# A change to a kernel

A Trainium2 kernel in raw Bass. Each change is traced through the code before it is run; then its result is given, and at the end why.

## The inputs

From the reference program:

~~~python
D_MODEL = 1024
BATCH = 1
SEQ = 512
DEPTH = 2
GRID_W = 64
CTX_LEN = 256
N_MIXERS = 3
DN_ALPHA = (2 * DEPTH) ** 0.25
DN_BETA = (8 * DEPTH) ** -0.25
LN_EPS = 1e-5
RK_HEAD = 64
RK_HEADS = D_MODEL // RK_HEAD
RK_DECAY_LORA = 64
RK_ICLR_LORA = 64
RK_GATE_LORA = 128
RK_DECAY_SCALE = math.exp(-0.5)
RK_GN_EPS = 64e-5
POOL_WINDOWS = (2, 4, 8, 16)
POOL_GROUP = D_MODEL // len(POOL_WINDOWS)
GDN_HEAD = 128
GDN_HEADS = D_MODEL // GDN_HEAD
GDN_CONV = 4
GDN_CHUNK = 64
GDN_NORM_EPS = 1e-6
GDN_IN = 4 * D_MODEL + 4 * GDN_HEADS
D_FF = 2816
N_EXPERTS = 8
TOP_K = 2
D_FF_EXPERT = 1408
N_RWKV_LAYERS = len(range(0, DEPTH, N_MIXERS))
N_POOL_LAYERS = len(range(1, DEPTH, N_MIXERS))
N_GDN_LAYERS = len(range(2, DEPTH, N_MIXERS))
N_DENSE_LAYERS = len(range(0, DEPTH, 2))
N_MOE_LAYERS = len(range(1, DEPTH, 2))
DEPTH_2 = 1
HEAD_DIM = 64
MIX_WIDTH = D_MODEL
WIDTH_A = MIX_WIDTH // 2
WIDTH_B = MIX_WIDTH - WIDTH_A
N_HEADS_A = WIDTH_A // HEAD_DIM
CONV_WIDTH = 3
def setup_inputs(seed=0):
    out = dict(first_inputs(seed))
    for name, value in second_inputs(seed + 1).items():
        if name != "x":
            out[name + "_2"] = value
    return out
def setup_inputs(seed=0):
    import zlib
    import numpy as np
    out = dict(_drawn_inputs(seed))
    spreads = {}
    factors = {'ctx': 5.675,
     'c_ctx': 5.844,
     'rk_w1': 3.408,
     'rk_w2': 3.507,
     'rk_k_k': 6.218,
     'rk_lnx_g': 3.09,
     'rk_lnx_b': 8.0,
     'moe_router_b': 5.662,
     'norm1_g_2': 3.198,
     'q_norm_a_2': 8.0,
     'k_norm_a_2': 8.0,
     'q_norm_b_2': 8.0,
     'k_norm_b_2': 8.0,
     'lambda_q1_2': 3.799,
     'lambda_k1_2': 3.555,
     'lambda_q2_2': 4.277,
     'lambda_k2_2': 3.64,
     'conv_b_2': 5.056}
    for name, (base, spread) in spreads.items():
        noise = np.random.default_rng([zlib.crc32(name.encode()), seed]).standard_normal(out[name].shape)
        drawn = base * np.exp(spread * noise) if base else spread * noise
        out[name] = jnp.asarray(drawn.astype(out[name].dtype))
    for name, factor in factors.items():
        out[name] = (out[name] * factor).astype(out[name].dtype)
    return out
~~~

## The kernel

This version passes the check below. Parts that the changes do not touch are left out, as marked.

~~~python
from contextlib import ExitStack
import numpy as np
from concourse import mybir
from concourse.bass import AP, IndirectOffsetOnAxis, ds
F32 = mybir.dt.float32
I32 = mybir.dt.int32
F32R = mybir.dt.float32r
ALU = mybir.AluOpType
ACT = mybir.ActivationFunctionType
AX = mybir.AxisListType.X
P = 128
D = 1024
KT = D // P
SEQ = 512
# ... lines 15 to 20 left out
NE = 8
FE = 1408
ET = FE // P
TT = SEQ // P
# ... lines 25 to 37 left out
SLOTS = 3
SLOT = FT * P
# ... lines 40 to 58 left out
class Marks:
    def __init__(self, sem, names, first=0):
        self.sem, self.names, self.next, self.first = sem, list(names), 0, first
        assert len(set(self.names)) == len(self.names)
    def at(self, name, it=0):
        return it * len(self.names) + self.names.index(name) + (1 + self.first)
    def trips(self, it):
        return it * len(self.names) + self.first
    def begin(self, eng):
        eng.sem_inc(self.sem, self.first)
    def did(self, name):
        assert self.names[self.next % len(self.names)] == name, (name, self.names[self.next % len(self.names)])
        self.next += 1
        return self.sem, 1
class Ring:
    def __init__(self, nc, ctx):
        self.all = ctx.enter_context(nc.sbuf_tensor("w_ring", [P, SLOTS * SLOT], F32))
        self.buf = [self.all[:, s * SLOT:(s + 1) * SLOT] for s in range(SLOTS)]
        self.loaded = [ctx.enter_context(nc.semaphore(f"w_loaded{s}")) for s in range(SLOTS)]
        self.used = [ctx.enter_context(nc.semaphore(f"w_used{s}")) for s in range(SLOTS)]
        self.drained = [ctx.enter_context(nc.semaphore(f"ps_drained{s}")) for s in range(SLOTS)]
        self.rounded = [ctx.enter_context(nc.semaphore(f"w_rounded{s}")) for s in range(SLOTS)]
        self.split = [ctx.enter_context(nc.semaphore(f"w_split{s}")) for s in range(SLOTS)]
        self.splits = [0] * SLOTS
        self.fills = [0] * SLOTS
        self.drains = [0] * SLOTS
# ... lines 85 to 94 left out
    def __init__(self, nc, ctx, ring, name, width):
        self.nc, self.ring, self.width = nc, ring, width
        hi, lo = (ctx.enter_context(nc.sbuf_tensor(f"sb_{q}_{name}", [P, SLOTS, width], F32R)) for q in ("hi", "lo"))
        self.hi, self.lo = ([t[:, s, :] for s in range(SLOTS)] for t in (hi, lo))
    def leading(self, act, s, trip):
        act.wait_ge(self.ring.loaded[s], (self.ring.fills[s] + trip + 1) * 16)
        self.nc.scalar.activation(self.hi[s], self.ring.buf[s][:, 0:self.width], ACT.Copy).then_inc(
            self.ring.rounded[s], 1)
    def rest(self, dve, s, trip):
        dve.wait_ge(self.ring.rounded[s], self.ring.splits[s] + trip + 1)
        w = self.ring.buf[s][:, 0:self.width]
        self.nc.vector.tensor_tensor(self.lo[s], w, self.hi[s].bitcast(F32), ALU.subtract).then_inc(self.ring.split[s], 1)
# ... lines 107 to 131 left out
    def __init__(self, kernel, ctx, name, up=FT):
        self.nc, self.ring, self.name, self.UP = kernel.nc, kernel.ring, name, up
        self.hi, self.lo = ([ctx.enter_context(self.nc.sbuf_tensor(f"sb_{q}_{name}{i}", [P, 2 * KT * P], F32R)) for i in range(2)]
                            for q in ("hi", "lo"))
        self.w_hi, self.w_lo, self.half, self.x_hi, self.x_lo = (
            kernel.sem(f"{name}_{q}") for q in ("weights_leading", "weights_rest", "half_used", "hidden_leading", "hidden_rest"))
# ... lines 138 to 143 left out
    def leading(self, act, item):
        n, at, width = self.where(item)
        before = item - 2
        if 0 <= before:
            if before >= self.UP and (before - self.UP) % 2 == 0:
                act.wait_ge(self.half, (before - self.UP) // 2 + 1)
            else:
                self.chunk_used(act, self.where(before)[0])
        act.wait_ge(self.ring.loaded[n % SLOTS], (self.ring.fills[n % SLOTS] + n // SLOTS + 1) * 16)
        self.nc.scalar.activation(self.hi[item % 2][:, 0:width], self.ring.buf[n % SLOTS][:, at:at + width], ACT.Copy).then_inc(
            self.w_hi, 1)
    def rest(self, dve, item):
        n, at, width = self.where(item)
        dve.wait_ge(self.w_hi, item + 1)
        self.nc.vector.tensor_tensor(self.lo[item % 2][:, 0:width], self.ring.buf[n % SLOTS][:, at:at + width],
                                     self.hi[item % 2][:, 0:width].bitcast(F32), ALU.subtract).then_inc(self.w_lo, 1)
    def up(self, pe, ps, n, hi, lo, entered=None):
# ... lines 161 to 197 left out
class Entry:
    def __init__(self, kernel, ctx, name, src, own, gamma, beta, layer, scale, shift, SQ, R, H, HH=None, HL=None):
        self.k, self.nc, self.src, self.own, self.SQ, self.R, self.H, self.HH, self.HL = kernel, kernel.nc, src, own, SQ, R, H, HH, HL
        self.gamma, self.beta, self.center = gamma, beta, beta is not None
        self.by, self.plus = (kernel.mod[:, layer, at:at + KT, 0] for at in (scale, shift))
        self.cols = kernel.sb(ctx, name + "_cols", 2, KT)
        self.squares = range(KT if self.center else 5)
        center = self.center
        self.pe_m = kernel.marks(name + "_pe", ["mean"] * center + ["var"])
        self.pool_m = kernel.marks(name + "_pool", ["s45"] * center)
        self.act_m = kernel.marks(name + "_act", [f"q{k}" for k in self.squares] + ["root"] + [f"h{k}" for k in range(1, KT, 2)] * (HH is not None)
                                  + [f"x{k}" for k in range(KT)] * (center and HH is not None))
        self.dve_m = kernel.marks(name + "_dve", (["s01", "s23", "s03"] + [f"c{k}" for k in range(KT)] if center else
                                                  ["q7", "q6", "s67", "q5", "s57"]) + ["by"] + ["scaled"] * center + ["plus", "rec"]
                                  + [x for k in range(KT + 2) for x in [f"n{k}"] * (k < KT) + [f"h{k - 2}"] * (k >= 2 and k % 2 == 0)]
                                   * (HH is not None))
    def pool(self):
        if self.center:
            self.nc.gpsimd.tensor_tensor(self.SQ[:, 2, :], self.src[:, 4, :], self.src[:, 5, :], ALU.add).then_inc(
                *self.pool_m.did("s45"))
    def tensor(self, pe, idle=None):
        ps, src, SQ, mean = self.k.ps, self.src, self.SQ, self.k.con("mean")
# ... lines 220 to 222 left out
                    pe.wait_ge(self.pool_m.sem, self.pool_m.at("s45"))
                if x == 3:
                    pe.wait_ge(self.dve_m.sem, self.dve_m.at("s03"))
# ... lines 226 to 231 left out
            pe.wait_ge(self.dve_m.sem, self.dve_m.at("s57"))
# ... lines 233 to 236 left out
        S, dve_m, act_m = self.nc.scalar, self.dve_m, self.act_m
# ... lines 238 to 242 left out
        act.wait_ge(self.pe_m.sem, self.pe_m.at("var"))
# ... lines 244 to 246 left out
    def scalar(self, act, weights):
        S, dve_m, act_m = self.nc.scalar, self.dve_m, self.act_m
        self.scalar_sums(act, weights)
        for k in range(KT):
            act.wait_ge(dve_m.sem, dve_m.at(f"n{k}"))
            S.activation(self.HH[:, k, :], self.own[:, k, :], ACT.Identity, bias=self.cols[:, 1, k:k + 1],
                         scale=self.cols[:, 0, k:k + 1]).then_inc(self.k.s_hi, 1)
            if k % 2:
                S.activation(self.H[:, k, :], self.own[:, k, :], ACT.Identity, bias=self.cols[:, 1, k:k + 1],
                             scale=self.cols[:, 0, k:k + 1]).then_inc(*act_m.did(f"h{k}"))
        if self.center:
            for k in range(KT):
                S.activation(self.k.X[:, k, :], self.own[:, k, :], ACT.Identity, bias=self.beta[:, k:k + 1],
                             scale=self.gamma[:, k:k + 1]).then_inc(*act_m.did(f"x{k}"))
    def vector_sums(self, dve, weights):
        V, SQ, R, src, own, dve_m, act_m, ps = (self.nc.vector, self.SQ, self.R, self.src, self.own, self.dve_m, self.act_m, self.k.ps)
# ... lines 263 to 265 left out
            dve.wait_ge(dve_m.sem, dve_m.at("s23"))
            V.tensor_tensor(SQ[:, 0, :], SQ[:, 0, :], SQ[:, 1, :], ALU.add).then_inc(*dve_m.did("s03"))
            dve.wait_ge(self.pe_m.sem, self.pe_m.at("mean"))
# ... lines 269 to 284 left out
        dve.wait_ge(act_m.sem, act_m.at("root"))
        V.reciprocal(R[:, :], R[:, :]).then_inc(*dve_m.did("rec"))
        dve.wait_ge(dve_m.sem, dve_m.at("rec"))
    def vector(self, dve, weights):
        V, R, src, own, dve_m, act_m = self.nc.vector, self.R, self.src, self.own, self.dve_m, self.act_m
        self.vector_sums(dve, weights)
        def whole(k):
            if k % 2:
                dve.wait_ge(act_m.sem, act_m.at(f"h{k}"))
            else:
                dve.wait_ge(self.k.s_hi, self.k.parted + k + 1)
# ... lines 296 to 298 left out
            V.tensor_tensor(self.HL[:, k, :], self.H[:, k, :], self.HH[:, k, :].bitcast(F32), ALU.subtract).then_inc(self.k.s_lo, 1)
        for k in range(KT + 2):
            if k < KT:
# ... lines 302 to 307 stand in the diff
def over_chunks(eng, n, body):
    trips = n // SLOTS
# ... lines 310 to 321 left out
def project(pe, ring, ps, n, m_tiles, k_tiles, moving, width=BANK, between=None):
# ... lines 323 to 332 left out
class Kernel:
    def __init__(self, nc, A):
        self.nc, self.A = nc, A
        self.ctx = ExitStack()
        self.held = []
    def sb(self, ctx, name, *shape):
        return ctx.enter_context(self.nc.sbuf_tensor("sb_" + name, [P, *shape], F32))
    def right(self, ctx, name):
        return ctx.enter_context(self.nc.sbuf_tensor("sb_" + name, [P, KT, SEQ], F32, side="right"))
    def before(self, name, *shape):
        with self.nc.sbuf_tensor(f"sb_{name}", [P, *shape], F32) as early:
            pass
        return early
    def shared(self, ctx, name, *shape):
        with self.nc.sbuf_tensor(f"sb_{name}", [P, *shape], F32) as whole:
            pass
        return whole, ctx.enter_context(self.nc.sbuf_tensor(f"sb_{name}_rest", [P, *shape], F32R))
    def marks(self, name, names, first=0):
        return Marks(self.sem(name), names, first)
    def sem(self, name):
        sem = self.nc.alloc_semaphore(name=name)
        self.held.append(sem)
        return sem
# ... lines 356 to 359 left out
    def col(self, name, i=0, n=1):
        a = COLS[name][0] + i
        return self.par[:, a:a + n]
    def con(self, name, i=0, n=P):
        a = CONST[name][0] + i
        return self.cst[:, a:a + n] if a < KEPT else self.masks[:, a - KEPT:a - KEPT + n]
    def keep_warm(self, pe, bank, products):
        for _ in range(products):
            pe.matmul(self.ps[:, bank, :], self.con("ones"), self.cst[:, 0:BANK], start=True, stop=True)
# ... lines 369 to 375 left out
            self.mod = self.sb(ctx, "mod", 3, 48, 2)
            self.tiny = self.sb(ctx, "tiny", 8)
            self.cs = self.sb(ctx, "c_silu", 3, KT, 2)
            self.ps = ctx.enter_context(nc.psum_tensor("ps", [P, 8, BANK], F32))
# ... lines 380 to 413 left out
        nc, A, ring, ps, mod = self.nc, self.A, self.ring, self.ps, self.mod
        S, V, G = nc.scalar, nc.vector, nc.gpsimd
        NR, NADA = KT // 2, 8
        R = SEQ // GRID_W
# ... lines 418 to 422 left out
        dve_m = self.marks("mix_dve", [f"{q}{k}" for q in ("xw", "xa", "xk", "xv") for k in range(KT)] + ["xr"])
        pe_m = self.marks("mix_pe", [f"{q}{k}" for q in ("w", "a") for k in range(KT)] + ["g"])
        act_m = self.marks("mix_act", ["w", "a", "g"])
        pool_m = self.marks("mix_pool", ["xg"])
# ... lines 427 to 653 left out
        nc, A, ring, ps = self.nc, self.A, self.ring, self.ps
        V, S, G = nc.vector, nc.scalar, nc.gpsimd
# ... lines 656 to 868 left out
                            pool.wait_ge(f_pe.sem, f_pe.at("norm", p))
# ... lines 870 to 951 left out
                            pe.wait_ge(o_act.sem, o_act.at("root", p - 2))
# ... lines 953 to 961 left out
                                    pe.wait_ge(f_act.sem, f_act.at("root", p + 2))
# ... lines 963 to 997 left out
                        def at(d):
                            return slice(chunk_at(n, d), chunk_at(n, d) + CH)
# ... lines 1000 to 1006 left out
                                pe.wait_ge(f_pool.sem, f_pool.at("R", p))
# ... lines 1008 to 1161 left out
                            act.wait_ge(o_pe.sem, o_pe.at("var", p))
# ... lines 1163 to 1221 left out
                                    dve.wait_ge(f_pool.sem, f_pool.at("R", p - 1))
# ... lines 1223 to 1227 left out
                            dve.wait_ge(f_act.sem, f_act.at("root", p))
# ... lines 1229 to 1239 left out
                            dve.wait_ge(o_pe.sem, o_pe.at("mean", p))
                            return V.tensor_tensor(YS[:, 1, :], YS[:, 0, :], ps[:, 6, :], ALU.subtract)
                        lo, hi = OUT_CUTS[int(x[3])]
                        dve.wait_ge(o_act.sem, o_act.at("root", p))
# ... lines 1244 to 1295 left out
    def residual(self, name, src, n, m_tiles, k_tiles, moving, layer, gate, alpha, load_x=None, parts=False):
        with ExitStack() as st:
            split = None
            if parts:
                split = Split(self.nc, st, self.ring, name, m_tiles * k_tiles * P)
                split.whole = [moving(k) for k in range(k_tiles)]
                split.x_hi, split.x_lo = (st.enter_context(self.nc.sbuf_tensor(f"sb_{name}_{q}", [P, k_tiles, SEQ], F32R))
# ... lines 1303 to 1309 left out
    def residual_block(self, name, src, n, m_tiles, k_tiles, moving, layer, gate, alpha, load_x, split):
        nc, ring, ps, X = self.nc, self.ring, self.ps, self.X
        T = X if alpha is None else self.T
        V = nc.vector
# ... lines 1314 to 1316 left out
        with nc.Block() as block:
            @block.sync
            def _(sp):
                if load_x is not None:
                    sp.dma_start(X[:, :, :], load_x).then_inc(s_x, 16)
                if split:
                    for c in range(SLOTS, n):
                        sp.wait_ge(ring.used[c % SLOTS], ring.used_at(c % SLOTS, c // SLOTS - 1))
                        sp.dma_start(ring.buf[c % SLOTS][:, 0:width], src[c]).then_inc(ring.loaded[c % SLOTS], 16)
                else:
                    load_chunks(sp, ring, src, n, width)
            @block.tensor
            def _(pe):
                if split:
                    self.keep_warm(pe, 5, 4)
                    split.project(pe, ps, n, m_tiles, k_tiles, lambda k: split.x_hi[:, k, :], lambda k: split.x_lo[:, k, :],
                                  (self.s_lo, self.parted))
                else:
                    project(pe, ring, ps, n, m_tiles, k_tiles, moving)
                if name == "wout":
                    self.keep_warm(pe, 6, 2)
# ... lines 1338 to 1354 left out
            def _(dve):
                if split:
                    for k in range(k_tiles):
                        dve.wait_ge(self.s_hi, self.parted + k + 1)
                        V.tensor_tensor(split.x_lo[:, k, :], split.whole[k], split.x_hi[:, k, :].bitcast(F32),
                                        ALU.subtract).then_inc(self.s_lo, 1)
# ... lines 1361 to 1364 left out
                def body(s, trip, c):
# ... lines 1366 to 1368 left out
                    for m in range(m_tiles):
                        t = T[:, ds(c * m_tiles + m, 1), :].rearrange("p a n -> p (a n)")
                        g = self.mod[:, layer, ds(c * m_tiles + (gate + m), 1), 0:1].rearrange("p a b -> p (a b)")
                        last = V.scalar_tensor_tensor(out=t, in0=ps[:, 2 * s + m, :], scalar=g, in1=t,
# ... lines 1373 to 1462 stand in the diff
        nc, A, ring, ps, H, X, mod = self.nc, self.A, self.ring, self.ps, self.H, self.X, self.mod
        S, V = nc.scalar, nc.vector
# ... lines 1465 to 1471 left out
        with ExitStack() as st:
            HID, REST = self.shared(st, "hid", FT, SEQ)
            G, ACC = self.sb(st, "silu", SLOTS, SEQ), self.sb(st, "ada_acc", 2, BANK)
            AW = [H[:, 4 * i:4 * i + 4, :].rearrange("p k n -> p (k n)") for i in range(2)]
# ... lines 1476 to 1480 left out
            def ada_scale(dve, j):
                if j >= 2:
                    dve.wait_ge(s_asum, j - 1)
                for kt in range(KT):
                    if kt % 4 == 0:
                        dve.wait_ge(s_aw[kt // 4], 16 * (j + 1))
                    w, scale = AW[kt // 4][:, kt % 4 * BANK:kt % 4 * BANK + BANK], self.cs[:, 1 + j // 12, kt, 0:1]
# ... lines 1488 to 1501 left out
            def ada_add(dve, j):
                layer, at = 1 + j // 12, 4 * (j % 12)
# ... lines 1504 to 1507 left out
            FEAT = st.enter_context(nc.sbuf_tensor("sb_ffn_features", [P, 2 * KT, SEQ], F32R))
            HH, HL = FEAT[:, 0:KT, :], FEAT[:, KT:2 * KT, :]
# ... lines 1510 to 1535 left out
                def _(pool):
                    enter.pool()
                    with pool.Fori(0, ITEMS + 2) as i:
                        pool.dma_start(self.A["x_rows"][ds(i * P, P), :], self.A["zeros"][:, 0:D]).then_inc(s_zero, 16)
                    with pool.Fori(NE, ITEMS) as i:
                        pool.dma_start(self.A["y_rows"][ds(i * P, P), :], self.A["zeros"][:, 0:D]).then_inc(s_zero, 16)
                    pool.wait_ge(s_zero, 16 * (ITEMS + 2 + ITEMS - NE))
# ... lines 1543 to 1611 left out
        self.T = self.right(self.t, "t_again")
    def pool(self):
        nc, ring, ps, X, T = self.nc, self.ring, self.ps, self.X, self.T
        V, S = nc.vector, nc.scalar
        R, WIDE = SEQ // GRID_W, GRID_W + 2 * PADW
# ... lines 1617 to 1620 left out
        dve_m = self.marks("pool_dve", [f"n{k}" for k in order] + [x for g in groups for x in
                                                                  [f"s{g}.{i}" for i in range(g + 1)] + [f"mean{g}", f"pooled{g}"]] + ["gps"])
        act_m = self.marks("pool_act", [f"h{k}" for k in order] + [f"x{k}" for k in order])
        Q = self.B0
        with ExitStack() as st:
# ... lines 1626 to 1633 left out
            with nc.Block() as block:
                @block.sync
                def _(sp):
                    sp.dma_start(ring.buf[0][:, 0:2048], self.A["w_pool"]).then_inc(s_w, 16)
                @block.gpsimd
                def _(pool):
                    enter.pool()
                    for at in (0, PADW + GRID_W):
                        nc.gpsimd.memset(pad[:, :, :, at:at + PADW], 0.0).then_inc(s_zero, 1)
# ... lines 1643 to 1669 left out
                def _(dve):
# ... lines 1671 to 1676 left out
                    for g in groups:
# ... lines 1678 to 1694 left out
                        last.then_inc(*dve_m.did(f"mean{g}"))
# ... lines 1696 to 1700 left out
                    V.tensor_tensor(gps[:, :], self.col("pscale", 0, 8), self.mod[:, 1, 16:24, 0], ALU.mult).then_inc(
                        *dve_m.did("gps"))
                    mine("gps")
                    dve.wait_ge(s_a, KT)
                    for x, m in enumerate(order):
# ... lines 1706 to 1712 stand in the diff
            self.items = st.enter_context(self.nc.sbuf_tensor("sb_items", [P, ITEMS + 2], I32))
            self.gates = self.sb(st, "gates", TT, 2)
            self.experts()
            self.collect()
        self.norm("ln11", self.T, self.col("lng", 24, 8), self.col("lnb", 24, 8), 1, 8, 0)
    def token_rows(self, buf, t):
        return buf[:, 2 * t:2 * t + 2, :].rearrange("p a n -> p (a n)")
    def experts(self):
        nc, A, ring, ps, H = self.nc, self.A, self.ring, self.ps, self.H
# ... lines 1722 to 1733 stand in the diff
        assert ROUND % SLOTS == 0 and KT * 2 * HCOL == SLOT and ET * YCOL == SLOT
        HTB = (3, 4, 3)
# ... lines 1736 to 1744 left out
        pe_m = trip_marks("moe_pe", [f"up{c}" for c in range(5)] + ["t0", "up5", "up6", "t1", "up7", "t2", "x0", "x1"]
                          + [f"down{j}" for j in range(DOWN)])
        act_m = trip_marks("moe_act", [f"silu{c}" for c in range(5)] + ["t0", "silu5", "silu6", "t1", "silu7", "t2", "x0", "x1"]
                           + [f"y{j}" for j in range(DOWN)])
        dve_m = trip_marks("moe_dve", [f"hid{c}" for c in range(5)] + ["t0", "hid5", "hid6", "t1", "hid7", "t2", "x0", "x1"])
        pool_m = trip_marks("moe_pool", ["y_written"])
        s_picked, s_first_hi, s_first_t = self.sem("moe_first_turned"), self.sem("moe_first_rounded"), self.sem("moe_first_copied")
        mark_of = [f"up{c}" if c < UP else f"down{c - UP}" for c in range(ROUND)]
        with ExitStack() as st:
            def parted(name, *shape):
                return (st.enter_context(nc.sbuf_tensor(f"sb_{name}_{q}", [P, *shape], F32R)) for q in ("hi", "lo"))
# ... lines 1756 to 1762 stand in the diff
            cmp, eq = (YO[:, i * spare:(i + 1) * spare].rearrange("p (t a b) -> p t a b", t=TT, a=NE) for i in range(2))
            pick = YO[:, 2 * spare:2 * spare + TT * P].rearrange("p (t n) -> p t n", t=TT)
            rank, E, Z, mx, first, second, sel, row, tmp, tmp2, tmp3, tmp4, jump = (
                self.sb(st, n, TT, NE) for n in ("rank", "rexp", "rz", "rmx", "sel1", "sel2", "sel", "rrow", "rtmp", "rtmp2",
                                                 "rtmp3", "rtmp4", "rjump"))
            rowf = self.sb(st, "rowf", TT, 2)
            rw, rb, low = self.sb(st, "rw", KT * NE), self.sb(st, "rb", NE), G[:, 1, 0:NE * NE]
# ... lines 1770 to 1775 stand in the diff
            def slot_at(c, i):
                return c % SLOTS, i * TURN + c // SLOTS
            def raw_at(c, i):
                return c % RAW, i * (ROUND // RAW) + c // RAW
            with nc.Block() as block:
# ... lines 1781 to 1822 left out
                def _(pe):
# ... lines 1824 to 1828 left out
                    def turn_hidden(b, i):
                        pe.wait_ge(dve_m.sem, dve_m.at(f"hid{min(UP - 1, ((4 * b + 4) * P - 1) // HCOL)}", i))
                        for k in range(4 * b, min(4 * b + 4, ET)):
                            last = pe.transpose(ps[:, HTB[b], (k % 4) * P:(k % 4 + 1) * P], HR[:, k * P:(k + 1) * P],
                                                self.con("id"))
                        last.then_inc(*pe_m.did(f"t{b}"))
                    def three(out, x_hi, x_lo, w_hi, w_lo, first, end):
# ... lines 1836 to 1848 stand in the diff
                            n = 2 * t + g
                            if n >= 4:
                                pe.wait_ge(s_ht, n - 3)
                            for k in range(4):
# ... lines 1853 to 1858 stand in the diff
                            last = pe.matmul(ps[:, 7, t * NE:(t + 1) * NE], before[:, :] if u == t else self.con("ones"),
                                             sel[:, u, :], start=(u == 0), stop=(u == t))
                    for u in range(TT):
                        last = pe.matmul(ps[:, 7, TT * NE:(TT + 1) * NE], self.con("ones"), sel[:, u, :],
# ... lines 1863 to 1866 left out
                    pe.wait_ge(route.sem, route.at("pick"))
# ... lines 1868 to 1874 left out
                    pe.wait_ge(route.sem, route.at("items"))
# ... lines 1876 to 1914 left out
                def _(act):
                    def leading(c, i):
                        s, at = slot_at(c, i)
                        r, n = raw_at(c, i)
                        act.wait_ge(loaded[r], (n + 1) * 16)
                        S.activation(WH[:, s, :], raw[r], ACT.Copy).then_inc(rounded[s], 1)
# ... lines 1921 to 1927 stand in the diff
                    act.wait_ge(route.sem, route.at("shift"))
                    S.activation(E[:, :, :], Z[:, :, :], ACT.Exp).then_inc(s_exp, 1)
# ... lines 1930 to 1936 stand in the diff
                                     ACT.Copy).then_inc(s_first_hi, 1)
                    act.wait_ge(route.sem, route.at("items"))
                    n = count(act)
# ... lines 1940 to 1965 left out
                def _(dve):
# ... lines 1967 to 1969 left out
                    def rest(c, i, between=None):
                        s, at = slot_at(c, i)
                        dve.wait_ge(rounded[s], at + 1)
                        if between is not None:
                            rest_of(c, i, slice(0, SLOT // 2))
                            between()
                        rest_of(c, i, slice(SLOT // 2 if between is not None else 0, SLOT)).then_inc(parts[s], 1)
                    def x_rest(half):
                        b = ps[:, XB[half], :].rearrange("p (k n) -> p k n", n=P)
                        return V.tensor_tensor(XL[:, 4 * half:4 * half + 4, :], b, XH[:, 4 * half:4 * half + 4, :].bitcast(F32),
                                               ALU.subtract)
                    def mine(name):
# ... lines 1982 to 1991 stand in the diff
                    other = L[:, :, :].unsqueeze(2).broadcast_to(full)
                    own = L[:, :, :].unsqueeze(3).broadcast_to(full)
                    V.tensor_tensor(cmp[:, :, :, :], other, own, ALU.is_gt).then_inc(*did("gt"))
                    V.tensor_tensor(eq[:, :, :, :], other, own, ALU.is_equal).then_inc(*did("eq"))
                    mine("eq")
                    tie = low[:, :].rearrange("p (a b) -> p a b", b=NE).unsqueeze(1).broadcast_to(full)
                    V.tensor_tensor(eq[:, :, :, :], eq[:, :, :, :], tie, ALU.mult).then_inc(*did("eqlow"))
                    mine("eqlow")
                    V.tensor_tensor(cmp[:, :, :, :], cmp[:, :, :, :], eq[:, :, :, :], ALU.add).then_inc(*did("beats"))
                    mine("beats")
                    V.tensor_reduce(rank[:, :, :], cmp[:, :, :, :], AX, ALU.add).then_inc(*did("rank"))
                    mine("rank")
                    V.tensor_scalar(first[:, :, :], rank[:, :, :], 0.5, None, ALU.is_lt).then_inc(*did("first"))
                    V.tensor_scalar(sel[:, :, :], rank[:, :, :], 1.5, None, ALU.is_lt).then_inc(*did("sel"))
                    mine("sel")
                    V.tensor_tensor(second[:, :, :], sel[:, :, :], first[:, :, :], ALU.subtract).then_inc(*did("second"))
# ... lines 2008 to 2083 left out
                    with dve.Fori(0, n) as i:
# ... lines 2085 to 2102 left out
                        for c in range(UP + 1, ROUND):
                            rest((c + 2) % ROUND, i + (c + 2) // ROUND)
                @block.gpsimd
                def _(pool):
                    for m in (pe_m, act_m, dve_m, pool_m):
# ... lines 2108 to 2113 stand in the diff
                        for c in range(2):
                            nc.gpsimd.indirect_dma_start(
                                A["x_rows"], IndirectOffsetOnAxis(ap=self.row_at[:, t, c:c + 1], axis=0),
# ... lines 2117 to 2120 left out
                    with pool.Fori(0, n) as i:
# ... lines 2122 to 2127 left out
                        pool.sem_inc(*pool_m.did("y_written"))
    def collect(self):
        nc, A, ps, T, X = self.nc, self.A, self.ps, self.T, self.X
# ... lines 2131 to 2137 left out
            def _(pool):
                for t in range(TT):
                    for c, buf in enumerate((YA, YB)):
                        nc.gpsimd.indirect_dma_start(
                            self.token_rows(buf, t), None, A["y_rows"],
                            IndirectOffsetOnAxis(ap=self.row_at[:, t, c:c + 1], axis=0)).then_inc(s_in[t], 16)
            @block.scalar
            def _(act):
                S.activation(T[:, :, :], X[:, :, :], ACT.Copy, scale=ALPHA).then_inc(s_t, 1)
# ... lines 2147 to 2405 left out
                def _(sp):
                    for t in range(TT):
                        if t >= 2:
                            sp.wait_ge(dve_m.sem, dve_m.at(f"b{last_of(t - 2, 0)}.1"))
                        if t:
                            self.first_bias(sp, GT2[t % 2], s_g[t % 2], t, GW)
                    sp.wait_ge(pe_m.sem, pe_m.at(f"s{U - 1}"))
                    sp.wait_ge(dve_m.sem, dve_m.at(f"b{U - 1}.1"))
                    self.first_weights(sp, self.A["w_out"], 2 * KT * P)
# ... lines 2415 to 2619 left out
                def _(pe):
                    enter.tensor(pe)
                    for c in range(FT):
                        flow.up(pe, ps, c, lambda k: HH[:, k, :], lambda k: HL[:, k, :], (self.s_lo, self.parted))
                    for c in range(KT):
                        flow.down(pe, ps, c, hidden_hi, hidden_lo)
                @block.gpsimd
                def _(pool):
                    for q in (*cv, *hid):
                        pool.sem_inc(q, 1)
                    nc.gpsimd.memset(UP[:, :, :, :], 0.0).then_inc(s_z, 1)
# ... lines 2631 to 2823 left out
~~~

## The check

Each version is built for the chip and then run in the instruction-level simulator with its race detector on. The run must end, and the outputs must be finite and agree with the reference within bounds. A version can fail by a data race, a semaphore race, a deadlock, NaN or inf, wrong values, a read of memory that it has not written, or a refusal by the build. The simulator fills memory that was never written with NaN and refuses most reads of bytes that still belong to an earlier tile.

## Change 1, to the kernel above

~~~diff
--- before.py
+++ after.py
@@ -302,6 +302,65 @@
                 V.tensor_tensor(own[:, k, :], src[:, k, :], R[:, :], ALU.mult).then_inc(*dve_m.did(f"n{k}"))
             if k >= 2:
                 whole(k - 2)
+class Norm:
+    def __init__(self, kernel, src, gamma, beta, layer, scale, shift, SQ, R):
+        self.k, self.nc, self.src, self.gamma, self.beta, self.SQ, self.R = kernel, kernel.nc, src, gamma, beta, SQ, R
+        self.layer, self.scale, self.shift = layer, scale, shift
+        tiles = range(KT)
+        self.pe_m, self.act_m, self.dve_m, self.pool_m = (Marks(sem, names, at) for sem, names, at in zip(kernel.norm_sems, (
+            ["mean", "var"], [f"q{k}" for k in tiles] + ["root"] + [f"x{k}" for k in tiles],
+            ["s01", "s23", "s03"] + [f"c{k}" for k in tiles] + ["rec"] + [f"n{k}" for k in tiles] + [f"h{k}" for k in tiles],
+            ["s45"]), kernel.normed))
+        kernel.normed = [at + len(m.names) for at, m in zip(kernel.normed, (self.pe_m, self.act_m, self.dve_m, self.pool_m))]
+    def pool(self):
+        self.nc.gpsimd.tensor_tensor(self.SQ[:, 2, :], self.src[:, 4, :], self.src[:, 5, :], ALU.add).then_inc(
+            *self.pool_m.did("s45"))
+    def tensor(self, pe, idle):
+        ps, src, SQ, mean = self.k.ps, self.src, self.SQ, self.k.con("mean")
+        for x, part in enumerate((src[:, 6, :], src[:, 7, :], SQ[:, 2, :], SQ[:, 0, :])):
+            if x == 2:
+                pe.wait_ge(self.pool_m.sem, self.pool_m.at("s45"))
+            if x == 3:
+                pe.wait_ge(self.dve_m.sem, self.dve_m.at("s03"))
+            last = pe.matmul(ps[:, 6, :], mean, part, start=(x == 0), stop=(x == 3))
+        last.then_inc(*self.pe_m.did("mean"))
+        for k in range(KT):
+            pe.wait_ge(self.act_m.sem, self.act_m.at(f"q{k}"))
+            last = pe.matmul(ps[:, 7, :], mean, SQ[:, k, :], start=(k == 0), stop=(k == KT - 1))
+        last.then_inc(*self.pe_m.did("var"))
+        self.k.keep_warm(pe, 5, idle)
+    def scalar(self, act, weights):
+        S, src, dve_m, act_m = self.nc.scalar, self.src, self.dve_m, self.act_m
+        for k in range(KT):
+            act.wait_ge(dve_m.sem, dve_m.at(f"c{k}"))
+            S.activation(self.SQ[:, k, :], src[:, k, :], ACT.Square).then_inc(*act_m.did(f"q{k}"))
+        weights()
+        act.wait_ge(self.pe_m.sem, self.pe_m.at("var"))
+        S.activation(self.R[:, :], self.k.ps[:, 7, :], ACT.Sqrt, bias=self.k.tiny[:, 0:1]).then_inc(*act_m.did("root"))
+        for k in range(KT):
+            act.wait_ge(dve_m.sem, dve_m.at(f"n{k}"))
+            S.activation(self.k.X[:, k, :], src[:, k, :], ACT.Identity, bias=self.beta[:, k:k + 1],
+                         scale=self.gamma[:, k:k + 1]).then_inc(*act_m.did(f"x{k}"))
+    def vector(self, dve, weights):
+        V, src, SQ, R, ps, dve_m, act_m = self.nc.vector, self.src, self.SQ, self.R, self.k.ps, self.dve_m, self.act_m
+        for a, b in ((0, 1), (2, 3)):
+            V.tensor_tensor(SQ[:, a // 2, :], src[:, a, :], src[:, b, :], ALU.add).then_inc(*dve_m.did(f"s{a}{b}"))
+        dve.wait_ge(dve_m.sem, dve_m.at("s23"))
+        V.tensor_tensor(SQ[:, 0, :], SQ[:, 0, :], SQ[:, 1, :], ALU.add).then_inc(*dve_m.did("s03"))
+        dve.wait_ge(self.pe_m.sem, self.pe_m.at("mean"))
+        for k in range(KT):
+            V.tensor_tensor(src[:, k, :], src[:, k, :], ps[:, 6, :], ALU.subtract).then_inc(*dve_m.did(f"c{k}"))
+        weights()
+        dve.wait_ge(act_m.sem, act_m.at("root"))
+        V.reciprocal(R[:, :], R[:, :]).then_inc(*dve_m.did("rec"))
+        dve.wait_ge(dve_m.sem, dve_m.at("rec"))
+        for k in range(KT):
+            V.tensor_tensor(src[:, k, :], src[:, k, :], R[:, :], ALU.mult).then_inc(*dve_m.did(f"n{k}"))
+        mod = self.k.mod
+        for k in range(KT):
+            dve.wait_ge(act_m.sem, act_m.at(f"x{k}"))
+            V.tensor_scalar(self.k.H[:, k, :], self.k.X[:, k, :], mod[:, self.layer, self.scale + k, 0:1],
+                            mod[:, self.layer, self.shift + k, 0:1], ALU.mult, ALU.add).then_inc(*dve_m.did(f"h{k}"))
 def with_next(n, s, trip, c, f):
     if not isinstance(c, int) or c + 1 < n:
         f((s + 1) % SLOTS, trip + (s == SLOTS - 1))
@@ -1373,90 +1432,23 @@
                                                       op0=ALU.mult, op1=ALU.add)
                     last.then_inc(ring.drained[s], 1)
                 over_chunks(dve, n, body)
-    def norm(self, name, src, gamma, beta, layer, scale, shift, center=True):
-        nc, ps, X, H, mod = self.nc, self.ps, self.X, self.H, self.mod
-        V, S = nc.vector, nc.scalar
-        tiles = range(KT)
-        squares = tiles if center else range(5)
-        pe_m, act_m, dve_m, pool_m = (Marks(sem, names, at) for sem, names, at in zip(self.norm_sems, (
-            ["mean"] * center + ["var"], [f"q{k}" for k in squares] + ["root"] + [f"x{k}" for k in tiles] * center,
-            ["s01", "s23", "s03"] * center + [f"c{k}" for k in tiles] * center
-            + ["gs", "q7", "q6", "s67", "q5", "s57"] * (not center) + ["rec"] + [f"n{k}" for k in tiles] + [f"h{k}" for k in tiles],
-            ["s45"] * center), self.normed))
-        self.normed = [at + len(m.names) for at, m in zip(self.normed, (pe_m, act_m, dve_m, pool_m))]
+    def norm(self, name, src, gamma, beta, layer, scale, shift):
         with ExitStack() as st:
             SQ, R = self.sb(st, name + "sq", KT, SEQ), self.sb(st, name + "r", SEQ)
-            gs = self.sb(st, name + "gs", KT)
-            with nc.Block() as block:
-                if center:
-                    @block.gpsimd
-                    def _(pool):
-                        nc.gpsimd.tensor_tensor(SQ[:, 2, :], src[:, 4, :], src[:, 5, :], ALU.add).then_inc(*pool_m.did("s45"))
+            whole = Norm(self, src, gamma, beta, layer, scale, shift, SQ, R)
+            with self.nc.Block() as block:
+                @block.gpsimd
+                def _(pool):
+                    whole.pool()
                 @block.tensor
                 def _(pe):
-                    if center:
-                        for x, part in enumerate((src[:, 6, :], src[:, 7, :], SQ[:, 2, :], SQ[:, 0, :])):
-                            if x == 2:
-                                pe.wait_ge(pool_m.sem, pool_m.at("s45"))
-                            if x == 3:
-                                pe.wait_ge(dve_m.sem, dve_m.at("s03"))
-                            last = pe.matmul(ps[:, 6, :], self.con("mean"), part, start=(x == 0), stop=(x == 3))
-                        last.then_inc(*pe_m.did("mean"))
-                    for k in squares:
-                        pe.wait_ge(act_m.sem, act_m.at(f"q{k}"))
-                        last = pe.matmul(ps[:, 7, :], self.con("mean"), SQ[:, k, :], start=(k == 0), stop=(k == KT - 1))
-                    if not center:
-                        pe.wait_ge(dve_m.sem, dve_m.at("s57"))
-                        last = pe.matmul(ps[:, 7, :], self.con("mean"), SQ[:, 7, :], start=False, stop=True)
-                    last.then_inc(*pe_m.did("var"))
-                    self.keep_warm(pe, 5, 14)
+                    whole.tensor(pe, 14)
                 @block.scalar
                 def _(act):
-                    for k in squares:
-                        if center:
-                            act.wait_ge(dve_m.sem, dve_m.at(f"c{k}"))
-                        S.activation(SQ[:, k, :], src[:, k, :], ACT.Square).then_inc(*act_m.did(f"q{k}"))
-                    act.wait_ge(pe_m.sem, pe_m.at("var"))
-                    S.activation(R[:, :], ps[:, 7, :], ACT.Sqrt, bias=self.tiny[:, 0:1] if center else self.tiny[:, 2:3]).then_inc(
-                        *act_m.did("root"))
-                    if center:
-                        for k in tiles:
-                            act.wait_ge(dve_m.sem, dve_m.at(f"n{k}"))
-                            S.activation(X[:, k, :], src[:, k, :], ACT.Identity, bias=beta[:, k:k + 1],
-                                         scale=gamma[:, k:k + 1]).then_inc(*act_m.did(f"x{k}"))
+                    whole.scalar(act, lambda: None)
                 @block.vector
                 def _(dve):
-                    if center:
-                        for a, b in ((0, 1), (2, 3)):
-                            V.tensor_tensor(SQ[:, a // 2, :], src[:, a, :], src[:, b, :], ALU.add).then_inc(*dve_m.did(f"s{a}{b}"))
-                        dve.wait_ge(dve_m.sem, dve_m.at("s23"))
-                        V.tensor_tensor(SQ[:, 0, :], SQ[:, 0, :], SQ[:, 1, :], ALU.add).then_inc(*dve_m.did("s03"))
-                        dve.wait_ge(pe_m.sem, pe_m.at("mean"))
-                        for k in tiles:
-                            V.tensor_tensor(src[:, k, :], src[:, k, :], ps[:, 6, :], ALU.subtract).then_inc(
-                                *dve_m.did(f"c{k}"))
-                    else:
-                        V.tensor_tensor(gs[:, :], gamma, mod[:, layer, scale:scale + KT, 0], ALU.mult).then_inc(
-                            *dve_m.did("gs"))
-                        for k, total in ((7, None), (6, "s67"), (5, "s57")):
-                            V.tensor_tensor(SQ[:, k, :], src[:, k, :], src[:, k, :], ALU.mult).then_inc(*dve_m.did(f"q{k}"))
-                            if total:
-                                dve.wait_ge(dve_m.sem, dve_m.at(f"q{k}"))
-                                V.tensor_tensor(SQ[:, 7, :], SQ[:, 7, :], SQ[:, k, :], ALU.add).then_inc(*dve_m.did(total))
-                    dve.wait_ge(act_m.sem, act_m.at("root"))
-                    V.reciprocal(R[:, :], R[:, :]).then_inc(*dve_m.did("rec"))
-                    dve.wait_ge(dve_m.sem, dve_m.at("rec"))
-                    for k in tiles:
-                        dst = src if center else H
-                        V.tensor_tensor(dst[:, k, :], src[:, k, :], R[:, :], ALU.mult).then_inc(*dve_m.did(f"n{k}"))
-                    for k in tiles:
-                        if center:
-                            dve.wait_ge(act_m.sem, act_m.at(f"x{k}"))
-                        else:
-                            dve.wait_ge(dve_m.sem, dve_m.at(f"n{k}"))
-                        V.tensor_scalar(H[:, k, :], X[:, k, :] if center else H[:, k, :],
-                                        mod[:, layer, scale + k, 0:1] if center else gs[:, k:k + 1],
-                                        mod[:, layer, shift + k, 0:1], ALU.mult, ALU.add).then_inc(*dve_m.did(f"h{k}"))
+                    whole.vector(dve, lambda: None)
     def rwkv_out(self):
         self.residual("wo", self.A["w_o"], 4, 2, KT, lambda k: self.B0[:, k, :], 0, 16, ALPHA, load_x=self.A["xT"], parts=True)
     def ffn(self):
@@ -1706,7 +1698,6 @@
                         dve.wait_ge(s_pe, x + 1)
                         V.scalar_tensor_tensor(out=T[:, m, :], in0=ps[:, m, :], scalar=gps[:, m:m + 1], in1=T[:, m, :],
                                                op0=ALU.mult, op1=ALU.add)
-        self.norm("ln10", T, self.col("lng", 16, 8), self.col("lnb", 16, 8), 1, 32, 24)
     def moe(self):
         with ExitStack() as st:
             self.row_at = st.enter_context(self.nc.sbuf_tensor("sb_row_at", [P, TT, 2], I32))
@@ -1722,12 +1713,12 @@
         HT, EXTRA = self.T, ITEMS - NE
         s_rc, s_l, s_pre, s_tr, s_ht, s_spread = (self.sem(q) for q in (
             "router_in", "logits", "prefix", "h_turned", "h_rows", "rows_spread"))
-        route = self.marks("router_dve", ["number", "lg", "gt", "eq", "eqlow", "beats", "rank", "first", "sel", "second", "max", "shift",
+        route = self.marks("router_dve", ["number", "flat", "lg", "gt", "eq", "eqlow", "beats", "rank", "first", "sel", "second", "max", "shift",
                                           "pre", "cnt", "pick", "gtc", "nt", "excl", "start", "fixed", "end", "total", "ge",
                                           "past", "of", "held", "capped", "items", "later", "later128", "base", "over", "row", "jump",
                                           "moved", "ra0", "ra1", "rb0", "rb1", "rows",
                                           "num", "den", "rec", "gate", "ga0", "ga1", "gb0", "gates"])
-        s_exp, s_number = self.sem("router_exp"), self.sem("row_numbers")
+        s_exp, s_number, s_lt = self.sem("router_exp"), self.sem("row_numbers"), self.sem("logits_turned")
         V, S = nc.vector, nc.scalar
         UP, DOWN = FE // HCOL, D // YCOL
         ROUND = UP + DOWN
@@ -1756,7 +1747,10 @@
             XI = self.sb(st, "x_in", D)
             G, HR = self.sb(st, "esilu", 2, HCOL), self.sb(st, "hid_rows", FE)
             YO = self.sb(st, "y_rows_out", D)
-            (XH, XL), (HH, HL), (WH, WL) = parted("x_feat", KT, P), parted("hid_feat", 12, P), parted("moe_w", SLOTS, SLOT)
+            (XH, XL), (HH, HL) = parted("x_feat", KT, P), parted("hid_feat", 12, P)
+            SQ = self.before("moe_squares", KT + 1, SEQ)
+            WL, WH = parted("moe_w", SLOTS, SLOT)
+            whole = Norm(self, self.T, self.col("lng", 16, 8), self.col("lnb", 16, 8), 1, 32, 24, SQ[:, 0:KT, :], SQ[:, KT, :])
             raw = [*ring.buf, *(t[:, :, :].rearrange("p k n -> p (k n)")[:, 0:SLOT] for t in (self.B0, self.H, self.T))]
             L = self.sb(st, "logit", TT, NE)
             spare = TT * NE * NE
@@ -1770,6 +1764,7 @@
             before, steps = G[:, 0, 0:P], self.sb(st, "steps", 4 + ITEMS)
             cnt, nt, start, end, base = (self.sb(st, n, NE) for n in ("rcntx", "rnt", "rstart", "rend", "rbase"))
             c3, c8 = self.sb(st, "c3", NE, 3), G[:, 1, NE * NE:2 * NE * NE].rearrange("p (a b) -> p a b", a=NE)
+            flat = HR[:, 2 * P:2 * P + SEQ]
             ge = HR[:, 0:EXTRA * NE].rearrange("p (a b) -> p a b", b=NE)
             it = self.sb(st, "ritem", ITEMS + 2)
             number = HR[:, EXTRA * NE:EXTRA * NE + P]
@@ -1836,13 +1831,13 @@
                         pe.matmul(out, x_lo, w_hi, start=first, stop=False)
                         pe.matmul(out, x_hi, w_lo, start=False, stop=False)
                         return pe.matmul(out, x_hi, w_hi, start=False, stop=end)
-                    self.keep_warm(pe, 5, 4)
+                    whole.tensor(pe, 2)
                     pe.wait_ge(s_rc, 80)
-                    pe.matmul(ps[:, 7, 0:P], self.con("ones"), before[:, :], start=True, stop=True).then_inc(s_number, 1)
-                    for t in range(TT):
-                        for k in range(KT):
-                            last = pe.matmul(ps[:, 6, t * NE:(t + 1) * NE], H[:, k, t * P:(t + 1) * P],
-                                             rw[:, k * NE:(k + 1) * NE], start=(k == 0), stop=(k == KT - 1))
+                    pe.matmul(ps[:, 0, 0:P], self.con("ones"), before[:, :], start=True, stop=True).then_inc(s_number, 1)
+                    self.keep_warm(pe, 5, 3)
+                    for k in range(KT):
+                        pe.wait_ge(whole.dve_m.sem, whole.dve_m.at(f"h{k}"))
+                        last = pe.matmul(ps[0:NE, 4, :], rw[:, k * NE:(k + 1) * NE], H[:, k, :], start=(k == 0), stop=(k == KT - 1))
                     last.then_inc(s_l, 1)
                     for t in range(TT):
                         for g in range(2):
@@ -1853,6 +1848,12 @@
                                 last = pe.transpose(ps[:, n % 4, k * P:(k + 1) * P], H[:, 4 * g + k, t * P:(t + 1) * P],
                                                     self.con("id"))
                             last.then_inc(s_tr, 1)
+                            if n == 1:
+                                pe.wait_ge(route.sem, route.at("flat"))
+                                for u in range(TT):
+                                    last = pe.matmul(ps[:, 6, u * NE:(u + 1) * NE], flat[0:NE, u * P:(u + 1) * P],
+                                                     self.con("id")[0:NE, 0:NE], start=True, stop=True)
+                                last.then_inc(s_lt, 1)
                     pe.wait_ge(route.sem, route.at("sel"))
                     for t in range(TT):
                         for u in range(t + 1):
@@ -1921,7 +1922,8 @@
                     def ahead(c, i):
                         act.wait_ge(pe_m.sem, pe_m.at(mark_of[c - 1], i) if c else pe_m.at(mark_of[ROUND - 1], i - 1))
                         leading((c + 2) % ROUND, i + (c + 2) // ROUND)
-                    leading(0, 0)
+                    whole.scalar(act, lambda: leading(0, 0))
+                    leading(1, 0)
                     for g in range(4):
                         act.wait_ge(s_tr, g + 1)
                         S.activation(HT[:, g, :], ps[:, g % 4, :], ACT.Copy).then_inc(s_ht, 1)
@@ -1930,7 +1932,6 @@
                     for g in range(4, 8):
                         act.wait_ge(s_tr, g + 1)
                         S.activation(HT[:, g, :], ps[:, g % 4, :], ACT.Copy).then_inc(s_ht, 1)
-                    leading(1, 0)
                     for half in range(2):
                         act.wait_ge(s_picked, half + 1)
                         S.activation(XH[:, 4 * half:4 * half + 4, :], ps[:, XB[half], :].rearrange("p (k n) -> p k n", n=P),
@@ -1982,10 +1983,12 @@
                         dve.wait_ge(route.sem, route.at(name))
                     did = route.did
                     full = [P, TT, NE, NE]
+                    whole.vector(dve, lambda: rest(0, 0))
                     dve.wait_ge(s_number, 1)
-                    V.tensor_copy(number, ps[:, 7, 0:P]).then_inc(*did("number"))
-                    rest(0, 0)
+                    V.tensor_copy(number, ps[:, 0, 0:P]).then_inc(*did("number"))
                     dve.wait_ge(s_l, 1)
+                    V.tensor_copy(flat[0:NE, :], ps[0:NE, 4, :]).then_inc(*did("flat"))
+                    dve.wait_ge(s_lt, 1)
                     V.tensor_tensor(L[:, :, :], ps[:, 6, 0:TT * NE].rearrange("p (t e) -> p t e", e=NE),
                                     rb[:, :].unsqueeze(1).broadcast_to([P, TT, NE]), ALU.add).then_inc(*did("lg"))
                     mine("lg")
@@ -2108,6 +2111,7 @@
                         m.begin(pool)
                     for q in parts:
                         pool.sem_inc(q, RAW // SLOTS)
+                    whole.pool()
                     pool.wait_ge(route.sem, route.at("rows"))
                     pool.wait_ge(s_ht, 8)
                     for t in range(TT):
~~~

### Trace

**Step 1. The hunks in order.**
- New class `Norm`: `Kernel.norm` with `center=True`, split per engine, with a `weights()` hook on ACT and DVE. It uses PSUM banks 6 (mean), 7 (var), 5 (warm).
- `Kernel.norm`: now wraps `Norm` with empty hooks; the `center=False` branch is gone.
- `pool()`: the closing `ln10` norm is removed.
- `route`: new mark `flat` after `number`; new semaphore `s_lt`.
- Buffers: `SQ = self.before("moe_squares", KT + 1, SEQ)`, then `WL, WH = parted("moe_w", SLOTS, SLOT)`. `Norm` takes `SQ[:, 0:KT, :]` and `SQ[:, KT, :]` as its R.
- `flat` is columns 256 to 767 of `HR`.
- PE: norm first; the row numbers move from bank 7 to bank 0; logits go to `ps[0:NE, 4, :]`; after turn n = 1 they are turned into bank 6.
- ACT: `whole.scalar` with `leading(0, 0)` as hook; `leading(1, 0)` comes earlier.
- DVE: `whole.vector` with `rest(0, 0)` as hook; the number copy reads bank 0; `flat` is copied, then `s_lt` is waited on.
- Pool: `whole.pool()` before the wait on `rows`.

**Step 2. Norm marks.** The names of the DVE list are s01, s23, s03, c0..c7, rec, n0..n7, h0..h7, which is 28. `vector` issues them in that order. ACT has q0..q7, root, x0..x7 (17), also in issue order. PE has two and Pool has one. `kernel.normed` rises by those lengths at construction, so `ln11` continues from the right values. The counts agree.

**Step 3. Where SQ lies.** `before` opens a tensor and closes it at once, so the next left-side allocation of the stack starts at the same byte. The next is the first tensor of the `parted` generator, bound to `WL`. The earlier `(XH, XL), (HH, HL)` are already unpacked. `FT` is 2816 / 128 = 22, so `SLOT` = 2816 words = 11264 bytes. SQ is 9 × 2048 = 18432 bytes. `WL` slot 0 covers bytes 0 to 11263: SQ tiles 0 to 4 and half of tile 5. Slot 1 covers 11264 to 22527: the rest of tile 5, tiles 6 and 7, and R at 16384. `WH` starts at 33792 and misses SQ. The hook `leading(0, 0)` writes `WH[:, 0, :]`, so ACT harms nothing.

**Step 4. Does `rest(0, 0)` wait for the squares to be read?** `slot_at(0, 0)` is (0, 0). Its only printed wait is `dve.wait_ge(rounded[s], at + 1)`, so `rounded[0] >= 1`. It then calls `rest_of`, whose body is left out; its part is the weight remainder of slot 0, which goes to WL, as `x_rest` does for XL. The increment comes from ACT's `leading(0, 0)`, issued after q7. So the writes of SQ by ACT are before it.

The readers are on PE: `pe.matmul(ps[:, 7, :], mean, SQ[:, k, :], ...)`, k = 0..7, each waiting on q{k}. Their first completion signal is `var`. ACT waits for `var` after `weights()`, and DVE waits for `root` after `weights()`. At k = 0, PE may start after q0; at k = 4, after q4; at k = 7, after q7. None of these reads is ahead of `rounded[0]` by any semaphore. The long ACT copy makes an overlap unlikely in time, but it is no order. DVE's write of bytes 0 to 11263 is therefore unordered with PE's reads of tiles 0 to 5. An omitted wait inside the SP loads could alter `loaded[0]`, yet no PE mark of this norm is named by unchanged code.

**Step 5. R and slot 1.** R is written by ACT `root`, inverted and read by DVE for n0..n7. `rest(0, 0)` stays below byte 11264, so R survives. `rest(1, 0)` comes in left-out DVE code after `whole.vector`, in which DVE waits for x0..x7; ACT issues each x{k} only after its wait for n{k}, so R's last reads on DVE are known complete and R raises no concern.

**Step 6. Bank 0: row numbers.** PE issues `pe.matmul(ps[:, 0, 0:P], ...)` with `s_number` += 1. DVE's queue holds all of `whole.vector`, up to h7, and only then `dve.wait_ge(s_number, 1)` and `V.tensor_copy(number, ps[:, 0, 0:P])`.

PE next waits h0..h7 for the logits in bank 4 and increments `s_l`. It then enters the turns. At t = 0, g = 0, n = 0: `if n >= 4` is false, so there is no wait, and four transposes write `ps[:, 0, 0:512]`. The last DVE event PE has seen is h7, which precedes the number copy. Is there another wait on `number`? The first `route` wait on PE is `flat`, reached only after n = 1. So columns 0 to 127 of bank 0 may be overwritten while, or before, DVE reads them. The old bank 7 was clear of the turns (banks 0 to 3); bank 0 is not. The Trainium skill's PSUM page also makes a TensorE write and a VectorE read in one bank and quadrant a collision.

At n = 4, the middle case, PE waits `s_ht >= 1`, which covers ACT's copy of bank 0, and at n = 7 it waits `s_ht >= 4`. Those protect later turns only.

**Step 7. Other banks.** Bank 4: `flat` is copied after `s_l`. Bank 6: the mean is read by DVE before c7, while the turned logits follow `flat`, later on DVE. Bank 7: `root` reads the variance, and the prefix matmuls wait for `sel`, which follows DVE's wait on `root`. All three are ordered.

**Step 8. Operands.** The logits multiply a stationary [128, 8] by [128, 512]: 8 output partitions, 512 fp32 columns, one bank. The turn multiplies [8, 128] by an [8, 8] identity; both start at partition 0. `HR` has 1408 columns, so `flat` fits. Rows 0 to 7 are written before being read. Legal.

**Step 9. T and H.** HT is T. ACT's HT copies follow its own x7 reads of T, and `s_tr` follows h7. H is read by PE tile by tile after h{k}. No cycle of waits appears: PE needs `flat`, DVE needs `s_l`, and PE gives `s_l` before asking.

**Step 10. Weighing.** At least two pairs lack an order on every schedule: `rest(0, 0)` over the squares, met first, and the first turn into bank 0 against the number copy, which rests wholly on printed lines. Wrong row numbers could follow, but the race detector should stop the run before values count. The forecast is a data race.

Verdict before the run: it fails with a data race (chance of passing: 5 in 100).

### Result

The version failed with a data race.

~~~text
RaceCondition: Single-core race (core 0)
WRITE(sb_moe_w_hi) without proper synchronization with prior op READ(sb_moe_squares) which is PE instruction #11187, but this WRITE is only synchronized with PE instructions through #11186.
Prior Instruction I-21601 :  PE Matmult wait:S[norm_act]>=1 out=[dt.float32@ps_set+3584:[[4096, 128], [1, 512]]] in=[dt.float32@sb_moe_squares_set:[[4608, 128], [1, 512]], dt.float32@sb_consts_set+384:[[896, 128], [1, 128]]] start_tensor_calc=True stop_tensor_calc=False tile_size=(128, 128) tile_position=(0, 0) 
Current Instruction I-22410 : DVE TensorTensor wait:S[moe_w_rounded0]>=1 out=[dt.float32r@sb_moe_w_hi_set:[[8448, 128], [1, 2816]]] in=[dt.float32@w_ring_set:[[8448, 128], [1, 2816]], dt.float32@sb_moe_w_lo_set:[[8448, 128], [1, 2816]]] op=AluOpType.subtract  update:S[moe_w_parts0]++1
~~~

## Trying a fix

Step 4 found this: `WL` is named `sb_moe_w_hi`; I-22410 is `rest(0, 0)`, holding `moe_w_rounded0` >= 1, and I-21601 is the k = 0 variance matmul, PE #11187. The DVE hook must wait for `var`. Step 6's bank 0 needs mending too: use bank 6.

~~~diff
--- before.py
+++ after.py
@@ -1834,5 +1834,5 @@
                     whole.tensor(pe, 2)
                     pe.wait_ge(s_rc, 80)
-                    pe.matmul(ps[:, 0, 0:P], self.con("ones"), before[:, :], start=True, stop=True).then_inc(s_number, 1)
+                    pe.matmul(ps[:, 6, 0:P], self.con("ones"), before[:, :], start=True, stop=True).then_inc(s_number, 1)
                     self.keep_warm(pe, 5, 3)
                     for k in range(KT):
@@ -1984,7 +1984,10 @@
                     did = route.did
                     full = [P, TT, NE, NE]
-                    whole.vector(dve, lambda: rest(0, 0))
+                    def first_rest():
+                        dve.wait_ge(whole.pe_m.sem, whole.pe_m.at("var"))
+                        rest(0, 0)
+                    whole.vector(dve, first_rest)
                     dve.wait_ge(s_number, 1)
-                    V.tensor_copy(number, ps[:, 0, 0:P]).then_inc(*did("number"))
+                    V.tensor_copy(number, ps[:, 6, 0:P]).then_inc(*did("number"))
                     dve.wait_ge(s_l, 1)
                     V.tensor_copy(flat[0:NE, :], ps[0:NE, 4, :]).then_inc(*did("flat"))
~~~

The `var` wait puts every read of the squares before the write to `WL`, and PE reaches `var` without needing `root`, so no cycle arises. In bank 6, q7 follows DVE's c7 read of the mean, and the turned logits wait for `flat`, issued after the number copy. No count or space changes. The remaining risk is left-out code, such as the loads into H and T, whose waits may not cover the moved norm. Chance of passing: 83 in 100.

The patched version passed the check.

The run confirms that the patched version passes the check; it was not run on a chip. The patch cures the reported fault with the wait on `var`, and gives up the overlap of `rest(0, 0)` with the variance matmuls. Calling `weights()` after the wait on `root` in `Norm.vector` would also order the write, but would delay it further. The move to bank 6 was not tested alone, so the run does not prove it.

## Why change 1 failed

The rule that decides the case is that a write over bytes shared with an earlier tensor must be ordered after the completion of every earlier read of them; a wait that covers only the writes that filled those bytes does not give that order. It comes from the race detector's message, and the Trainium skill's overview agrees: engines are ordered only by semaphores. Before the change the norm's block had ended before the experts' block began.

Whether a chip would be harmed is unclear (not run). The ACT copy of `leading(0, 0)` stands between q7 and the write and may leave PE time to finish, but nothing guarantees it.

The trace in hindsight. The forecast was right, and step 4 decided it. Step 4 inferred the target of the left-out `rest_of`; the message confirms it, with 2816 elements written to `sb_moe_w_hi`. Step 5 placed `rest(1, 0)` in left-out code. Step 8 did not test whether `flat` overlaps `number` in HR, whose offset needs the left-out ITEMS.

The second fault, in step 6, stands on printed lines, but no run reported it. The patched version lacks it: the numbers go to bank 6, whose mean was read by c7 before q7 let PE continue, and whose next write waits for `flat`, issued after the number copy.

To carry over. When a scratch tensor is laid under a later buffer and a prefetch is moved into the scratch's lifetime, compute which bytes each early write covers, and find what orders it after the completion of the last read of those bytes, directly or through another engine's signal, not merely after the scratch's writers.
